# A change to a kernel

A Trainium2 kernel in raw Bass. Each change is traced through the code before it is run; then its result is given, and at the end why.

## The inputs

From the reference program:

~~~python
D_MODEL = 1024
BATCH = 1
SEQ = 256
DEPTH = 1
DEC_BATCH = 1
DEC_SEQ = 1024
PAST_LEN = 512
GRID_W = 64
HEAD_DIM = 64
ATTN_SCALE = HEAD_DIM ** -0.5
EPS = 1e-6
NA_HEADS = 8
NA_WIDTH = NA_HEADS * HEAD_DIM
NA_KH = 8
NA_KW = 16
NA_QCB = 16
NA_KCB = 32
NA_NCB = GRID_W // NA_QCB
WA_Q_HEADS = 8
WA_KV_HEADS = 2
WA_GROUP = WA_Q_HEADS // WA_KV_HEADS
WA_WIDTH = WA_Q_HEADS * HEAD_DIM
WA_KV_WIDTH = WA_KV_HEADS * HEAD_DIM
WINDOW = 128
WA_BLOCK = 128
ROPE_HALF = HEAD_DIM // 2
ROPE_BASE = 10000.0
IN_SPLITS = (NA_WIDTH, NA_WIDTH, NA_WIDTH, NA_WIDTH,
             WA_WIDTH, WA_KV_WIDTH, WA_KV_WIDTH, WA_WIDTH,
             D_MODEL, D_MODEL)
D_IN = 4 * NA_WIDTH + 2 * WA_WIDTH + 2 * WA_KV_WIDTH + 2 * D_MODEL
kernel_name = "hybrid_natten_swa_diffusion_step"
_drawn_inputs = setup_inputs
def setup_inputs(seed: int = 0) -> dict:
    key = jax.random.key(seed)
    ks = jax.random.split(key, 20)
    f32 = jnp.float32
    nrm = lambda k, shp, s: jax.random.normal(k, shp, f32) * s
    return {
        "x_prompt": nrm(ks[0], (BATCH, SEQ, D_MODEL), 1.0),
        "x_sample": nrm(ks[1], (DEC_BATCH, DEC_SEQ, D_MODEL), 1.0),
        "cache_a_k": nrm(ks[2], (DEC_BATCH, DEPTH, PAST_LEN, NA_HEADS, HEAD_DIM), 1.0),
        "cache_a_v": nrm(ks[3], (DEC_BATCH, DEPTH, PAST_LEN, NA_HEADS, HEAD_DIM), 1.0),
        "cache_b_k": nrm(ks[4], (DEC_BATCH, DEPTH, PAST_LEN, WA_KV_HEADS, HEAD_DIM), 1.0),
        "cache_b_v": nrm(ks[5], (DEC_BATCH, DEPTH, PAST_LEN, WA_KV_HEADS, HEAD_DIM), 1.0),
        "c": nrm(ks[6], (DEC_BATCH, D_MODEL), 1.0),
        "c_ctx": nrm(ks[7], (D_MODEL,), 1.0),
        "w_ada": nrm(ks[8], (DEPTH, D_MODEL, 3 * D_MODEL), D_MODEL ** -0.5),
        "b_ada": nrm(ks[9], (DEPTH, 3 * D_MODEL), 0.02),
        "w_in": nrm(ks[10], (DEPTH, D_MODEL, D_IN), D_MODEL ** -0.5),
        "rpb_a": nrm(ks[11], (DEPTH, NA_HEADS, 2 * NA_KH - 1, 2 * NA_KW - 1), 0.1),
        "sink_b": nrm(ks[12], (DEPTH, WA_Q_HEADS), 0.5),
        "w_br_a": nrm(ks[13], (DEPTH, NA_WIDTH, D_MODEL), NA_WIDTH ** -0.5),
        "w_br_b": nrm(ks[14], (DEPTH, WA_WIDTH, D_MODEL), WA_WIDTH ** -0.5),
        "w_out": nrm(ks[15], (DEPTH, D_MODEL, D_MODEL), D_MODEL ** -0.5),
        "final_norm_g": 1.0 + nrm(ks[16], (D_MODEL,), 0.02),
    }
def setup_inputs(seed=0):
    import zlib
    import numpy as np
    out = dict(_drawn_inputs(seed))
    spreads = {}
    factors = {'cache_a_k': 3.364,
     'cache_a_v': 3.015,
     'cache_b_k': 3.808,
     'cache_b_v': 3.406,
     'rpb_a': 64.0,
     'sink_b': 28.856,
     'final_norm_g': 8.197}
    for name, (base, spread) in spreads.items():
        noise = np.random.default_rng([zlib.crc32(name.encode()), seed]).standard_normal(out[name].shape)
        drawn = base * np.exp(spread * noise) if base else spread * noise
        out[name] = __import__('jax').numpy.asarray(drawn.astype(out[name].dtype))
    for name, factor in factors.items():
        out[name] = (out[name] * factor).astype(out[name].dtype)
    return out
~~~

## The kernel

This version passes the check below. Parts that the changes do not touch are left out, as marked.

~~~python
from contextlib import ExitStack
import numpy as np
import concourse.bass as bass
from concourse import mybir
F32 = mybir.dt.float32
F32R = mybir.dt.float32r
ALU = mybir.AluOpType
ACT = mybir.ActivationFunctionType
AX = mybir.AxisListType
P = 128
D = 1024
KD = D // P
LAT, PROMPT = 1024, 256
TOK = LAT + PROMPT
PAST = 512
HD = 64
GRID_W = 64
ROWS = LAT // GRID_W
NA_HEADS, NA_KH, NA_KW = 8, 8, 16
QR, QC = 8, 16
KR, KC = 12, 32
NCB = GRID_W // QC
KC0 = [min(max(j * QC - (KC - QC) // 2, 0), GRID_W - KC) for j in range(NCB)]
BIAS_TYPE = [0, 1, 1, 2]
TYPE_BLOCK = [0, 1, 3]
TYPE_OFF = [KC0[j] - j * QC for j in TYPE_BLOCK]
BR, BC = 16, 48
WINDOW = 128
NB = KR * KC
SW = PAST + NB
PAIRS = 4
EPS = 1e-6
QSCALE = -(HD ** -0.5)
BIG = 1e30
VH = 10
UNIT = 320
UNITS = TOK // UNIT
GROUPS = [(0, 512), (512, 512), (1024, 256)]
GATE_BLOCKS = 24
GPP = 3
STEPS = 10
CHUNKS = [1, 1] + [4] * 8
CHUNK0 = [sum(CHUNKS[:s]) for s in range(STEPS)]
NCHUNK = sum(CHUNKS)
def split_mm(eng, out, lhs, rhs, n_k, begun=None):
    for k in range(n_k):
        for i, (a, b) in enumerate(((0, 0), (0, 1), (1, 0))):
            mm = eng.matmul(out, lhs(a, k), rhs(b, k), start=(k == 0 and i == 0), stop=(k == n_k - 1 and i == 2))
            if begun is not None and k == 0 and i == 0:
                mm.then_inc(begun, 1)
    return mm
def split(eng, hi, lo, src, one, hi_sem, hi_value, lo_sem):
    eng.tensor_tensor(hi, src, one[:, :].to_broadcast(list(src.shape)), ALU.mult).then_inc(hi_sem, 1)
    eng.wait_ge(hi_sem, hi_value)
    eng.tensor_tensor(lo, src, hi.bitcast(F32), ALU.subtract).then_inc(lo_sem, 1)
def startup(nc, io, hm, ident, wv, wkb):
    with ExitStack() as ctx:
        def sb(name, shape, dt=F32):
            return ctx.enter_context(nc.sbuf_tensor(name, shape, dt))
        def ps(name, shape):
            return ctx.enter_context(nc.psum_tensor(name, shape, F32))
        def sem(name):
            return nc.alloc_semaphore(name=name)
        XG = [(0, 4), (4, 4), (8, 2)]
# ... lines 65 to 75 left out
        ss = sb("ss", [P, 12])
        rms = sb("rms", [P, 12])
        rstd = sb("rstd", [P, 12])
        epsc = sb("epsc", [P, 1])
        one = sb("one", [P, 1])
# ... lines 81 to 83 left out
        small_in, ident_in, kraw_in, eps_set = sem("small_in"), sem("ident_in"), sem("kraw_in"), sem("eps_set")
        x_in = [sem(f"x_in{g}") for g in range(3)]
        wada_in = [sem(f"wada_in{i}") for i in range(4)]
        vraw_in = [sem(f"vraw_in{i}") for i in range(2)]
        silu_done, wada_used, mod_row, mod_t, mod_c, mod_ready = (
            sem(n) for n in ("silu_done", "wada_used", "mod_row", "mod_t", "mod_c", "mod_ready"))
        sq_done, rms_done, rstd_done, xn_done, xt_done = (
            sem(n) for n in ("sq_done", "rms_done", "rstd_done", "xn_done", "xt_done"))
        h_done, hi_done, lo_done, v_hi, v_lo, k_hi, k_lo = (
            sem(n) for n in ("h_done", "hi_done", "lo_done", "v_hi", "v_lo", "k_hi", "k_lo"))
        block = ctx.enter_context(nc.Block())
# ... lines 95 to 124 left out
        def _(pool):
            pool.memset(epsc[:, :], EPS).then_inc(eps_set, 1)
            pool.memset(one[:, :], 1.0).then_inc(eps_set, 1)
            pool.wait_ge(eps_set, 2)
            for k in range(KD):
                pool.wait_ge(vraw_in[k % 2], 16 * (k // 2 + 1))
                split(pool, wv[:, 0, k, :], wv[:, 1, k, :], vraw[:, k % 2, :], one, v_hi, k + 1, v_lo)
            pool.wait_ge(kraw_in, 16)
            split(pool, wkb[:, 0, :], wkb[:, 1, :], kraw[:, :], one, k_hi, 1, k_lo)
# ... lines 134 to 163 left out
        def _(pe):
            pe.wait_ge(silu_done, 1)
            for i in range(2 * KD):
                k, half = i // 2, i % 2
                pe.wait_ge(wada_in[i % 4], 16 * (i // 4 + 1))
                for c in range(2):
                    mm = pe.matmul(mod_ps[0:2, 2 * half + c, :], scol[:, k, :], wada[:, i % 4, c * 512:(c + 1) * 512],
                                   start=(k == 0), stop=(k == KD - 1))
                mm.then_inc(wada_used, 1)
            pe.wait_ge(ident_in, 16)
            pe.wait_ge(mod_row, 1)
            for b in range(2 * KD):
                mm = pe.transpose(mod_ps[:, 0, 2 * b:2 * b + 2], modrow[0:2, b * P:(b + 1) * P], ident[0:2, 0:2])
            mm.then_inc(mod_t, 1)
            for i, (g, k) in enumerate(chunks):
                pe.wait_ge(xn_done, XG[g][0] + XG[g][1])
                if i >= 2:
                    pe.wait_ge(h_done, i - 1)
                for t in range(XG[g][1]):
                    mm = pe.transpose(t_ps[:, i % 2, t * P:(t + 1) * P], x[:, g % 2, t, k * P:(k + 1) * P], ident[:, :])
                mm.then_inc(xt_done, 1)
# ... lines 185 to 216 left out
def values(nc, io, hm, wv, wkb):
    with ExitStack() as ctx:
        def sb(name, shape, dt=F32):
            return ctx.enter_context(nc.sbuf_tensor(name, shape, dt))
        def ps(name, shape):
            return ctx.enter_context(nc.psum_tensor(name, shape, F32))
        def sem(name):
            return nc.alloc_semaphore(name=name)
# ... lines 225 to 235 left out
        small_in, table_in, silu_done = sem("v_small_in"), sem("v_table_in"), sem("v_silu")
        wg_in = [sem(f"wg_in{i}") for i in range(2)]
        wg_used, g_row, g_out = sem("wg_used"), sem("g_row"), sem("g_out")
        mm_done, v_hi, v_lo, v_copy = sem("v_mm"), sem("v_hi2"), sem("v_lo2"), sem("v_copy")
# ... lines 240 to 243 left out
        block = ctx.enter_context(nc.Block())
        TT = TOK // P
        NU = 2 * TT
        HW = VH * HD // 2
# ... lines 248 to 305 left out
        def _(act):
            act.wait_ge(small_in, 32)
            act.activation(gsc[:, :, :], gcc[:, :, :], ACT.Silu).then_inc(silu_done, 1)
            for u in range(NU):
                t, n = u // 2, u % 2
                act.wait_ge(mm_done, u + 1)
                if t >= 2 and n == 0:
                    act.wait_ge(v_out[t % 2], 16 * (t // 2))
                if t * P >= LAT:
                    act.activation(vout[:, t - LAT // P, n * HW:(n + 1) * HW], v_ps[:, u % 4, 0:HW], ACT.Copy
                                   ).then_inc(v_copy, 1)
                act.activation(vst[:, t % 2, 5 * n:5 * n + 5, 0:HD],
                               v_ps[:, u % 4, 0:HW].rearrange("p (h c) -> p h c", c=HD), ACT.Copy).then_inc(v_hi, 1)
            for g, (t0, n) in enumerate(GROUPS):
                act.wait_ge(mm_done, NU + g + 1)
                if g == 1:
                    act.wait_ge(k_lo, 1)
                if g == 2:
                    act.wait_ge(k_lo, 2)
                act.activation((rot if g == 2 else raw)[:, 0:n], v_ps[:, (NU + g) % 4, 0:n], ACT.Copy).then_inc(k_raw, 1)
        @block.gpsimd
        def _(pool):
            pool.wait_ge(table_in, 32)
            for g, (t0, n) in enumerate(GROUPS[:2]):
                pool.wait_ge(k_swp, g + 1)
                pool.tensor_tensor(swp[:, :], swp[:, :], sin[:, t0:t0 + n], ALU.mult).then_inc(k_sin, 1)
# ... lines 332 to 360 left out
def pairs(nc, io, hm, ident, branch):
    A = branch == "a"
    with ExitStack() as ctx:
        def sb(name, shape, dt=F32):
            return ctx.enter_context(nc.sbuf_tensor(f"{name}_{branch}", shape, dt))
        def ps(name, shape):
            return ctx.enter_context(nc.psum_tensor(f"{name}_{branch}", shape, F32))
        def sem(name):
            return nc.alloc_semaphore(name=f"{name}_{branch}")
        w = sb("w", [P, 3, 2, D], F32R)
        wraw = sb("wraw", [P, D])
# ... lines 372 to 376 left out
        CH = 2 if A else 1
# ... lines 378 to 385 left out
        one, qscale = sb("one", [P, 1]), sb("qscale", [P, 1])
# ... lines 387 to 410 left out
        PROJ = 2 if A else 1
        TILES = PROJ + GPP
        SLOT = [0, 1, 2, 0, 1] if A else [0, 1, 2, 1]
        NG = PROJ * 3
# ... lines 415 to 418 left out
        w_in, q_in = sem("w_in"), sem("q_in")
        craw_in, w_hi, w_lo = sem("craw_in"), sem("w_hi"), sem("w_lo")
        w_begun, w_scaled = sem("w_begun"), sem("w_scaled")
# ... lines 422 to 429 left out
        esk_done, den_done, r_done, p_done = sem("esk_done"), sem("den_done"), sem("r_done"), sem("p_done")
# ... lines 431 to 436 left out
        nsk_done, ones_set = sem("nsk_done"), sem("ones_set")
        block = ctx.enter_context(nc.Block())
        base = 0 if A else PAIRS
        def grid(ap, r0, nr, c0, ncol):
            return ap[..., 0:LAT].rearrange("p (r c) -> p r c", c=GRID_W)[:, r0:r0 + nr, c0:c0 + ncol]
# ... lines 442 to 707 left out
                def high(s, chunks):
                    for c in chunks:
                        n = CHUNK0[s] + c
                        cols = len(chunk_blocks(s)[c]) * P
                        act.wait_ge(t_done, p * NCHUNK + n + 1)
                        if c == 0:
                            act.wait_ge(pva_done, p * STEPS + s)
                        if c == 2:
                            act.wait_ge(pvb_done, p * (STEPS - 2) + s - 2)
                        act.activation(pt[:, 0, c * 512:c * 512 + cols], t_ps[:, n % 2, 0:cols], ACT.Copy
                                       ).then_inc(hi_done, 1)
# ... lines 719 to 829 left out
                def low(s, chunks):
                    for c in chunks:
                        n = CHUNK0[s] + c
                        cols = len(chunk_blocks(s)[c]) * P
                        dve.wait_ge(hi_done, p * NCHUNK + n + 1)
                        dve.tensor_tensor(pt[:, 1, c * 512:c * 512 + cols], t_ps[:, n % 2, 0:cols],
                                          pt[:, 0, c * 512:c * 512 + cols].bitcast(F32), ALU.subtract).then_inc(lo_done, 1)
# ... lines 837 to 918 left out
def merge(nc, io, mg):
    with ExitStack() as ctx:
        def sb(name, shape, dt=F32):
            return ctx.enter_context(nc.sbuf_tensor(f"{name}_m", shape, dt))
        def sem(name):
            return nc.alloc_semaphore(name=f"{name}_m")
        og = sb("og", [P, 2, KD, TOK], F32R)
        wraw = sb("wraw", [P, 2, D])
        w = sb("w", [P, 2, 2, D], F32R)
        gt = sb("gt", [P, 2, 2, 512])
        tp = sb("tp", [P, 2, 2, 512])
        one = sb("one", [P, 1])
        ones_set = sem("ones_set")
        ya = ctx.enter_context(nc.psum_tensor("ya", [P, 4, 512], F32))
        yb = ctx.enter_context(nc.psum_tensor("yb", [P, 4, 512], F32))
        wraw_in = [sem("wraw_in0"), sem("wraw_in1")]
        gt_in = [sem("gt_in0"), sem("gt_in1")]
        w_hi, w_lo, w_begun = sem("w_hi"), sem("w_lo"), sem("w_begun")
        act_done, prod, summed, hi, lo, y_done = (sem(n) for n in ("act", "prod", "summed", "hi", "lo", "y_done"))
        block = ctx.enter_context(nc.Block())
        PIECES = [(e, t0, n) for e in range(2) for t0, n in GROUPS]
        TURNS = KD // 2
        NP = 6 * TURNS
        @block.sync
        def _(sp):
            def load_w(jj, e):
                sp.wait_ge(w_lo, jj * 2)
                sp.dma_start(wraw[:, e, :], io["w_br"][jj * 2 + e]).then_inc(wraw_in[e], 16)
            with sp.Fori(0, TURNS) as b:
                for n, (e, t0, tn) in enumerate(PIECES):
                    if n < 2:
                        sp.wait_ge(prod, b * 6)
                    else:
                        sp.wait_ge(prod, b * 6 + n - 1)
                    sp.dma_start(gt[:, n % 2, 0, 0:tn], io["o_d"][b * 2 + e, :, t0:t0 + tn]).then_inc(gt_in[n % 2], 16)
                    sp.dma_start(gt[:, n % 2, 1, 0:tn], io["gates_d"][b * 2 + e, :, t0:t0 + tn]).then_inc(gt_in[n % 2], 16)
            with sp.Fori(0, TURNS) as jj:
                for n, (e, t0, tn) in enumerate(PIECES):
                    if n % 3 == 0:
                        load_w(jj, e)
                    if n < 2:
                        sp.wait_ge(prod, NP + jj * 12)
                    else:
                        sp.wait_ge(prod, NP + jj * 12 + 2 * (n - 1))
                    for which in range(2):
                        sp.dma_start(gt[:, n % 2, which, 0:tn],
                                     io["gates_d"][jj * 2 + (8 + 8 * which + e), :, t0:t0 + tn]).then_inc(gt_in[n % 2], 16)
        @block.scalar
        def _(act):
            with act.Fori(0, TURNS) as b:
                for n, (e, t0, tn) in enumerate(PIECES):
                    act.wait_ge(gt_in[n % 2], (b * 3 + n // 2 + 1) * 32)
                    act.activation(gt[:, n % 2, 1, 0:tn], gt[:, n % 2, 1, 0:tn], ACT.Silu).then_inc(act_done, 1)
            with act.Fori(0, TURNS) as jj:
                for n, (e, t0, tn) in enumerate(PIECES):
                    act.wait_ge(gt_in[n % 2], (jj * 3 + n // 2 + 1 + NP // 2) * 32)
                    act.activation(gt[:, n % 2, :, 0:tn], gt[:, n % 2, :, 0:tn], ACT.Sigmoid).then_inc(act_done, 1)
                    act.wait_ge(summed, jj * 6 + n + 1)
                    act.activation(mg[:, 0, jj * 2 + e, t0:t0 + tn], tp[:, n % 2, 0, 0:tn], ACT.Copy).then_inc(hi, 1)
        @block.gpsimd
        def _(pool):
            pool.memset(one[:, :], 1.0).then_inc(ones_set, 1)
            pool.wait_ge(ones_set, 1)
            with pool.Fori(0, TURNS) as b:
                for n, (e, t0, tn) in enumerate(PIECES):
                    pool.wait_ge(hi, b * 6 + n + 1)
                    pool.tensor_tensor(og[:, 1, b * 2 + e, t0:t0 + tn], tp[:, n % 2, 0, 0:tn],
                                       og[:, 0, b * 2 + e, t0:t0 + tn].bitcast(F32), ALU.subtract).then_inc(lo, 1)
            with pool.Fori(0, TURNS) as jj:
                for e in range(2):
                    pool.wait_ge(wraw_in[e], (jj + 1) * 16)
                    pool.wait_ge(w_begun, jj * 2 + e)
                    split(pool, w[:, e, 0, :], w[:, e, 1, :], wraw[:, e, :], one, w_hi, jj * 2 + e + 1, w_lo)
                for n, (e, t0, tn) in enumerate(PIECES):
                    pool.wait_ge(hi, NP + jj * 6 + n + 1)
                    pool.tensor_tensor(mg[:, 1, jj * 2 + e, t0:t0 + tn], tp[:, n % 2, 0, 0:tn],
                                       mg[:, 0, jj * 2 + e, t0:t0 + tn].bitcast(F32), ALU.subtract).then_inc(lo, 1)
        @block.tensor
        def _(pe):
            pe.wait_ge(lo, NP)
            with pe.Fori(0, TURNS) as jj:
                for n, (e, t0, tn) in enumerate(PIECES):
                    if n % 3 == 0:
                        pe.wait_ge(w_lo, jj * 2 + e + 1)
                    pe.wait_ge(prod, NP + jj * 12 + (2 * (n - 3) if n > 3 else 0))
                    for br, y in ((0, ya), (1, yb)):
                        split_mm(pe, y[:, n % 4, 0:tn], lambda a, k: w[:, e, a, (4 * br + k) * P:(4 * br + k + 1) * P],
                                 lambda b, k: og[:, b, 4 * br + k, t0:t0 + tn], 4,
                                 w_begun if n % 3 == 0 and br == 0 else None).then_inc(y_done, 1)
        @block.vector
        def _(dve):
            with dve.Fori(0, TURNS) as b:
                for n, (e, t0, tn) in enumerate(PIECES):
                    dve.wait_ge(act_done, b * 6 + n + 1)
                    if n < 2:
                        dve.wait_ge(lo, b * 6)
                    else:
                        dve.wait_ge(lo, b * 6 + n - 1)
                    dve.tensor_tensor(tp[:, n % 2, 0, 0:tn], gt[:, n % 2, 0, 0:tn], gt[:, n % 2, 1, 0:tn], ALU.mult
                                      ).then_inc(prod, 1)
                    dve.wait_ge(prod, b * 6 + n + 1)
                    dve.tensor_copy(og[:, 0, b * 2 + e, t0:t0 + tn], tp[:, n % 2, 0, 0:tn]).then_inc(hi, 1)
            with dve.Fori(0, TURNS) as jj:
                for n, (e, t0, tn) in enumerate(PIECES):
                    dve.wait_ge(act_done, NP + jj * 6 + n + 1)
                    dve.wait_ge(y_done, (jj * 6 + n) * 2 + 2)
                    if n < 2:
                        dve.wait_ge(lo, NP + jj * 6)
                    else:
                        dve.wait_ge(lo, NP + jj * 6 + n - 1)
                    for br, y in ((0, ya), (1, yb)):
                        dve.tensor_tensor(tp[:, n % 2, br, 0:tn], y[:, n % 4, 0:tn], gt[:, n % 2, br, 0:tn], ALU.mult
                                          ).then_inc(prod, 1)
                    dve.wait_ge(prod, NP + (jj * 6 + n) * 2 + 2)
                    dve.tensor_tensor(tp[:, n % 2, 0, 0:tn], tp[:, n % 2, 0, 0:tn], tp[:, n % 2, 1, 0:tn], ALU.add
                                      ).then_inc(summed, 1)
def output(nc, io, mg):
    with ExitStack() as ctx:
        def sb(name, shape, dt=F32):
            return ctx.enter_context(nc.sbuf_tensor(f"{name}_o", shape, dt))
        def sem(name):
            return nc.alloc_semaphore(name=f"{name}_o")
        wraw = sb("wraw", [P, 2, D])
        w = sb("w", [P, 2, KD, D], F32R)
        x = sb("x", [P, 2, D])
        y = sb("y", [P, 2, D])
        gate = sb("gate", [P, 2 * D])
        gain = sb("gain", [P, D])
        sq = sb("sq", [P, D])
        ss, rms, rstd = sb("ss", [P, 2]), sb("rms", [P, 2]), sb("rstd", [P, 2])
        epsc = sb("eps", [P, 1])
        y_ps = ctx.enter_context(nc.psum_tensor("y_ps", [P, 4, D], F32))
        wraw_in = [sem("wraw_in0"), sem("wraw_in1")]
        x_in = [sem("x_in0"), sem("x_in1")]
        y_out = [sem("y_out0"), sem("y_out1")]
        rows_in, eps_set, w_hi, w_lo, mm_done, gated, res, sq_done, rms_done, r_done, y_done = (
            sem(n) for n in ("rows_in", "eps_set", "w_hi", "w_lo", "mm", "gated", "res", "sq", "rms", "r", "y"))
        block = ctx.enter_context(nc.Block())
        TT = TOK // P
        TURNS = TT // 2
        @block.sync
        def _(sp):
            for k in range(KD):
                if k >= 2:
                    sp.wait_ge(w_lo, k - 1)
                sp.dma_start(wraw[:, k % 2, :], io["w_out"][:, k, :]).then_inc(wraw_in[k % 2], 16)
            sp.dma_start(gate[:, :], io["gate_d"].rearrange("a b -> (a b)").rearrange("(o n) -> o n", o=1).to_broadcast([P, 2 * D])
                         ).then_inc(rows_in, 16)
            sp.dma_start(gain[:, :], io["gain"].to_broadcast([P, D])).then_inc(rows_in, 16)
            with sp.Fori(0, TURNS) as i:
                for e in range(2):
                    sp.wait_ge(res, i * 2)
                    sp.dma_start(x[:, e, :], io["x"][bass.ds(i * 256 + e * P, P), :]).then_inc(x_in[e], 16)
                for e in range(2):
                    sp.wait_ge(y_done, i * 2 + e + 1)
                    sp.dma_start(io["y"][bass.ds(i * 256 + e * P, P), :], y[:, e, :]).then_inc(y_out[e], 16)
            sp.wait_ge(y_out[0], TURNS * 16)
            sp.wait_ge(y_out[1], TURNS * 16)
        @block.gpsimd
        def _(pool):
            pool.memset(epsc[:, :], EPS).then_inc(eps_set, 1)
            with pool.Fori(0, TURNS) as i:
                for e in range(2):
                    pool.wait_ge(x_in[e], (i + 1) * 16)
                    pool.wait_ge(gated, i * 2 + e + 1)
                    pool.tensor_tensor(y[:, e, :], y[:, e, :], x[:, e, :], ALU.add).then_inc(res, 1)
        @block.tensor
        def _(pe):
            for t in range(TT):
                if t == 0:
                    pe.wait_ge(w_lo, KD)
                if t >= 4:
                    pe.wait_ge(gated, t - 3)
                for n in range(2):
                    mm = split_mm(pe, y_ps[:, t % 4, n * 512:(n + 1) * 512], lambda a, k: mg[:, a, k, t * P:(t + 1) * P],
                                  lambda b, k: w[:, b, k, n * 512:(n + 1) * 512], KD)
                mm.then_inc(mm_done, 1)
        @block.scalar
        def _(act):
            for k in range(KD):
                act.wait_ge(wraw_in[k % 2], 16 * (k // 2 + 1))
                act.activation(w[:, 0, k, :], wraw[:, k % 2, :], ACT.Copy).then_inc(w_hi, 1)
            act.wait_ge(eps_set, 1)
            with act.Fori(0, TURNS) as i:
                for e in range(2):
                    act.wait_ge(res, i * 2 + e + 1)
                    act.wait_ge(r_done, i * 2)
                    act.activation(sq[:, :], y[:, e, :], ACT.Square, accum_out=ss[:, e:e + 1]).then_inc(sq_done, 1)
                    act.wait_ge(sq_done, i * 2 + e + 1)
                    act.activation(rms[:, e:e + 1], ss[:, e:e + 1], ACT.Sqrt, bias=epsc[:, 0:1], scale=1.0 / D
                                   ).then_inc(rms_done, 1)
        @block.vector
        def _(dve):
            for k in range(KD):
                dve.wait_ge(w_hi, k + 1)
                dve.tensor_tensor(w[:, 1, k, :], wraw[:, k % 2, :], w[:, 0, k, :].bitcast(F32), ALU.subtract
                                  ).then_inc(w_lo, 1)
            dve.wait_ge(rows_in, 32)
            with dve.Fori(0, TURNS) as i:
                for e in range(2):
                    dve.wait_ge(mm_done, i * 2 + e + 1)
                    dve.wait_ge(y_out[e], i * 16)
                    dve.tensor_tensor(y[:, e, :], y_ps[:, bass.ds((i % 2) * 2 + e, 1), :].rearrange("p a b -> p (a b)"),
                                      gate[:, bass.ds((i // 4) * D, D)], ALU.mult).then_inc(gated, 1)
                for e in range(2):
                    dve.wait_ge(rms_done, i * 2 + e + 1)
                    dve.reciprocal(rstd[:, e:e + 1], rms[:, e:e + 1]).then_inc(r_done, 1)
                    dve.wait_ge(r_done, i * 2 + e + 1)
                    dve.scalar_tensor_tensor(out=y[:, e, :], in0=y[:, e, :], scalar=rstd[:, e:e + 1], in1=gain[:, :],
                                             op0=ALU.mult, op1=ALU.mult).then_inc(y_done, 1)
def build(nc, io):
    before = nc.snapshot_sems()
    with ExitStack() as ctx:
        hm = ctx.enter_context(nc.sbuf_tensor("h", [P, 2, KD, TOK], F32R))
        ident = ctx.enter_context(nc.sbuf_tensor("ident_sb", [P, P], F32))
        with ExitStack() as first:
            wv = first.enter_context(nc.sbuf_tensor("wv", [P, 2, KD, VH * HD], F32R))
            wkb = first.enter_context(nc.sbuf_tensor("wkb", [P, 2, D], F32R))
# ... lines 1137 to 1142 left out
    with ExitStack() as ctx:
        mg = ctx.enter_context(nc.sbuf_tensor("mg", [P, 2, KD, TOK], F32R))
        merge(nc, io, mg)
        output(nc, io, mg)
def constants():
# ... lines 1148 to 1163 left out
    half = HD // 2
# ... lines 1165 to 1169 left out
    c["cos"] = np.tile(np.concatenate([cos, cos], 1).reshape(HD, LAT), (2, 1))
    c["sin"] = np.tile(np.concatenate([-sin, sin], 1).reshape(HD, LAT), (2, 1))
# ... lines 1172 to 1202 left out
SCRATCH = {"v_d": [TOK, VH * 2 * HD], "kb_d": [2, 2, HD, TOK], "gates_d": [GATE_BLOCKS, P, TOK],
           "o_d": [KD, P, TOK], "gate_d": [2, D]}
OUTS = {"y": [TOK, D], "new_ak": [PAIRS, P, PROMPT], "new_av": [PROMPT, 8 * HD], "new_bk": [P, PROMPT],
        "new_bv": [PROMPT, 2 * HD]}
def kernel(**inputs):
# ... lines 1208 to 1211 left out
    io = {}
    for name, a in arrays.items():
        io[name[3:]] = nc.dram_tensor(name, list(a.shape), mybir.dt.from_np(a.dtype), kind="ExternalInput").ap()
    for name, shape in SCRATCH.items():
        io[name] = nc.dram_tensor(name, shape, F32, kind="Internal").ap()
    for name, shape in OUTS.items():
        io[name] = nc.dram_tensor(name, shape, F32, kind="ExternalOutput").ap()
# ... lines 1219 to 1226 left out
~~~

## The check

Each version is built for the chip and then run in the instruction-level simulator with its race detector on. The run must end, and the outputs must be finite and agree with the reference within bounds. A version can fail by a data race, a semaphore race, a deadlock, NaN or inf, wrong values, a read of memory that it has not written, or a refusal by the build. The simulator fills memory that was never written with NaN and refuses most reads of bytes that still belong to an earlier tile.

## Change 1, to the kernel above

~~~diff
--- before.py
+++ after.py
@@ -916,216 +916,279 @@
                     if s > 0:
                         low(s - 1, range(2, CHUNKS[s - 1]))
                 add_halves(STEPS - 1)
-def merge(nc, io, mg):
+def finish(nc, io):
     with ExitStack() as ctx:
         def sb(name, shape, dt=F32):
-            return ctx.enter_context(nc.sbuf_tensor(f"{name}_m", shape, dt))
+            return ctx.enter_context(nc.sbuf_tensor(f"{name}_f", shape, dt))
         def sem(name):
-            return nc.alloc_semaphore(name=f"{name}_m")
-        og = sb("og", [P, 2, KD, TOK], F32R)
-        wraw = sb("wraw", [P, 2, D])
-        w = sb("w", [P, 2, 2, D], F32R)
-        gt = sb("gt", [P, 2, 2, 512])
-        tp = sb("tp", [P, 2, 2, 512])
-        one = sb("one", [P, 1])
-        ones_set = sem("ones_set")
-        ya = ctx.enter_context(nc.psum_tensor("ya", [P, 4, 512], F32))
-        yb = ctx.enter_context(nc.psum_tensor("yb", [P, 4, 512], F32))
-        wraw_in = [sem("wraw_in0"), sem("wraw_in1")]
-        gt_in = [sem("gt_in0"), sem("gt_in1")]
-        w_hi, w_lo, w_begun = sem("w_hi"), sem("w_lo"), sem("w_begun")
-        act_done, prod, summed, hi, lo, y_done = (sem(n) for n in ("act", "prod", "summed", "hi", "lo", "y_done"))
+            return nc.alloc_semaphore(name=f"{name}_f")
+        CT = 256
+        CHUNKS_ = TOK // CT
+        PIECES = 4
+        GSLOTS = 4
+        wb = sb("wb", [P, 2, KD, D], F32R)
+        wo = sb("wo", [P, 2, KD, D], F32R)
+        og = sb("og", [P, 2, KD, CT], F32R)
+        oz = sb("oz", [P, 2, 2, 2, CT])
+        gt = sb("gt", [P, GSLOTS, 2, CT])
+        tp = sb("tp", [P, 2, 2, CT])
+        mg = sb("mg", [P, 2, KD, CT], F32R)
+        x, y = sb("x", [P, 2, D]), sb("y", [P, 2, D])
+        gate, gain = sb("gate", [P, D]), sb("gain", [P, D])
+        ss, rms, rstd = sb("ss", [P, 2]), sb("rms", [P, 2]), sb("rstd", [P, 2])
+        epsc = sb("eps", [P, 1])
+        b_ps = ctx.enter_context(nc.psum_tensor("b_ps", [P, 2, 2, 512], F32))
+        y_ps = ctx.enter_context(nc.psum_tensor("y_ps", [P, 2, D], F32))
+        w_in = [sem(f"w_in{s}") for s in range(4)]
+        w_hi, w_lo_dve, w_lo_pool = sem("w_hi"), sem("w_lo_dve"), sem("w_lo_pool")
+        oz_in = [sem("oz_in0"), sem("oz_in1")]
+        silu_done, og_prod, og_hi, og_lo = (sem(n) for n in ("silu", "og_prod", "og_hi", "og_lo"))
+        gt_in = [sem(f"gt_in{s}") for s in range(GSLOTS)]
+        sig_done, b_done, b_prod, summed, mg_hi, mg_lo = (
+            sem(n) for n in ("sig", "b_done", "b_prod", "summed", "mg_hi", "mg_lo"))
+        x_in, y_out = [sem("x_in0"), sem("x_in1")], [sem("y_out0"), sem("y_out1")]
+        gate_in, gain_in, eps_set = sem("gate_in"), sem("gain_in"), sem("eps_set")
+        y_mm, gated, res, sq_done, rms_done, r_done, y_done = (
+            sem(n) for n in ("y_mm", "gated", "res", "sq", "rms", "r", "y"))
         block = ctx.enter_context(nc.Block())
-        PIECES = [(e, t0, n) for e in range(2) for t0, n in GROUPS]
-        TURNS = KD // 2
-        NP = 6 * TURNS
+        WT = 2 * KD
+        DVE_TILES = [m for m in range(WT) if m < KD or m % 2 == 0]
+        POOL_TILES = [m for m in range(WT) if m not in DVE_TILES]
+        AHEAD = 3
+        EXTRA = [[3], [4], [5], [6], [7, 8], [9, 10], [11, 12], [13, 14, 15]]
+        def raw_w(m):
+            return (x, y)[m % 4 // 2][:, m % 2, :]
+        def parts(m):
+            w = wb if m < KD else wo
+            return w[:, 0, m % KD, :], w[:, 1, m % KD, :]
+        def wait_split(eng, m):
+            if m in DVE_TILES:
+                eng.wait_ge(w_lo_dve, DVE_TILES.index(m) + 1)
+            else:
+                eng.wait_ge(w_lo_pool, POOL_TILES.index(m) + 1)
+        def turns(eng, body):
+            body(0, True, False)
+            with eng.Fori(1, CHUNKS_ - 1) as i:
+                body(i, False, False)
+            body(CHUNKS_ - 1, False, True)
         @block.sync
         def _(sp):
-            def load_w(jj, e):
-                sp.wait_ge(w_lo, jj * 2)
-                sp.dma_start(wraw[:, e, :], io["w_br"][jj * 2 + e]).then_inc(wraw_in[e], 16)
-            with sp.Fori(0, TURNS) as b:
-                for n, (e, t0, tn) in enumerate(PIECES):
-                    if n < 2:
-                        sp.wait_ge(prod, b * 6)
+            def load_w(m):
+                if m >= 4:
+                    wait_split(sp, m - 4)
+                src = io["w_br"][m] if m < KD else io["w_out"][:, m - KD, :]
+                sp.dma_start(raw_w(m), src).then_inc(w_in[m % 4], 16)
+            def load_oz(i, n):
+                tok = bass.ds(i * CT, CT)
+                srcs = [io[d][2 * n:2 * n + 2, :, tok].rearrange("b p t -> p b t") for d in ("o_d", "gates_d")]
+                if not (isinstance(i, int) and i == 0 and n < 2):
+                    sp.wait_ge(og_lo, i * PIECES + n - 1)
+                for which in range(2):
+                    sp.dma_start(oz[:, n % 2, which, :, :], srcs[which]).then_inc(oz_in[n % 2], 16)
+            def load_gt(i, j):
+                src = io["gates_d"][8:24, :, bass.ds(i * CT, CT)].rearrange("(w j) p t -> j p w t", w=2)[j]
+                if not (isinstance(i, int) and i == 0 and j < GSLOTS):
+                    sp.wait_ge(b_prod, i * 2 * KD + 2 * (j - GSLOTS + 1))
+                sp.dma_start(gt[:, j % GSLOTS, :, :], src).then_inc(gt_in[j % GSLOTS], 16)
+            load_oz(0, 0)
+            load_oz(0, 1)
+            load_w(0)
+            load_w(1)
+            load_oz(0, 2)
+            load_oz(0, 3)
+            for j in range(GSLOTS):
+                load_gt(0, j)
+                load_w(j + 2)
+            def body(i, first, last):
+                for j in range(GSLOTS, KD):
+                    if first:
+                        load_w(2 * j - 2)
+                        load_w(2 * j - 1)
+                    load_gt(i, j)
+                if first:
+                    load_w(WT - 2)
+                    load_w(WT - 1)
+                    sp.dma_start(gain[:, :], io["gain"].to_broadcast([P, D])).then_inc(gain_in, 16)
+                if not last:
+                    load_oz(i + 1, 0)
+                    load_oz(i + 1, 1)
+                for e in range(2):
+                    src = io["x"][bass.ds(i * CT + e * P, P), :]
+                    if first:
+                        wait_split(sp, WT - 1 - e)
+                        wait_split(sp, WT - 3 - e)
                     else:
-                        sp.wait_ge(prod, b * 6 + n - 1)
-                    sp.dma_start(gt[:, n % 2, 0, 0:tn], io["o_d"][b * 2 + e, :, t0:t0 + tn]).then_inc(gt_in[n % 2], 16)
-                    sp.dma_start(gt[:, n % 2, 1, 0:tn], io["gates_d"][b * 2 + e, :, t0:t0 + tn]).then_inc(gt_in[n % 2], 16)
-            with sp.Fori(0, TURNS) as jj:
-                for n, (e, t0, tn) in enumerate(PIECES):
-                    if n % 3 == 0:
-                        load_w(jj, e)
-                    if n < 2:
-                        sp.wait_ge(prod, NP + jj * 12)
-                    else:
-                        sp.wait_ge(prod, NP + jj * 12 + 2 * (n - 1))
-                    for which in range(2):
-                        sp.dma_start(gt[:, n % 2, which, 0:tn],
-                                     io["gates_d"][jj * 2 + (8 + 8 * which + e), :, t0:t0 + tn]).then_inc(gt_in[n % 2], 16)
+                        sp.wait_ge(sq_done, i * 2 + e - 1)
+                    sp.dma_start(x[:, e, :], src).then_inc(x_in[e], 16)
+                stream = io["gate_d"][bass.ds(i // (LAT // CT), 1), :].to_broadcast([P, D])
+                if not first:
+                    sp.wait_ge(gated, i * 4)
+                sp.dma_start(gate[:, :], stream).then_inc(gate_in, 16)
+                if not last:
+                    load_oz(i + 1, 2)
+                    load_oz(i + 1, 3)
+                    for j in range(GSLOTS):
+                        load_gt(i + 1, j)
+                for e in range(2):
+                    dst = io["y"][bass.ds(i * CT + e * P, P), :]
+                    sp.wait_ge(y_done, i * 2 + e + 1)
+                    sp.dma_start(dst, y[:, e, :]).then_inc(y_out[e], 16)
+            turns(sp, body)
+            sp.wait_ge(y_out[0], CHUNKS_ * 16)
+            sp.wait_ge(y_out[1], CHUNKS_ * 16)
         @block.scalar
         def _(act):
-            with act.Fori(0, TURNS) as b:
-                for n, (e, t0, tn) in enumerate(PIECES):
-                    act.wait_ge(gt_in[n % 2], (b * 3 + n // 2 + 1) * 32)
-                    act.activation(gt[:, n % 2, 1, 0:tn], gt[:, n % 2, 1, 0:tn], ACT.Silu).then_inc(act_done, 1)
-            with act.Fori(0, TURNS) as jj:
-                for n, (e, t0, tn) in enumerate(PIECES):
-                    act.wait_ge(gt_in[n % 2], (jj * 3 + n // 2 + 1 + NP // 2) * 32)
-                    act.activation(gt[:, n % 2, :, 0:tn], gt[:, n % 2, :, 0:tn], ACT.Sigmoid).then_inc(act_done, 1)
-                    act.wait_ge(summed, jj * 6 + n + 1)
-                    act.activation(mg[:, 0, jj * 2 + e, t0:t0 + tn], tp[:, n % 2, 0, 0:tn], ACT.Copy).then_inc(hi, 1)
+            def silu(i, n):
+                act.wait_ge(oz_in[n % 2], (i * (PIECES // 2) + n // 2 + 1) * 32)
+                act.activation(oz[:, n % 2, 1, :, :], oz[:, n % 2, 1, :, :], ACT.Silu).then_inc(silu_done, 1)
+            def high(m):
+                act.wait_ge(w_in[m % 4], (m // 4 + 1) * 16)
+                act.activation(parts(m)[0], raw_w(m), ACT.Copy).then_inc(w_hi, 1)
+            def sigmoid(i, j):
+                act.wait_ge(gt_in[j % GSLOTS], (i * (KD // GSLOTS) + j // GSLOTS + 1) * 16)
+                act.activation(gt[:, j % GSLOTS, :, :], gt[:, j % GSLOTS, :, :], ACT.Sigmoid).then_inc(sig_done, 1)
+            silu(0, 0)
+            silu(0, 1)
+            high(0)
+            silu(0, 2)
+            silu(0, 3)
+            high(1)
+            high(2)
+            act.wait_ge(eps_set, 1)
+            def body(i, first, last):
+                sigmoid(i, 0)
+                for j in range(KD):
+                    if j + 1 < KD:
+                        sigmoid(i, j + 1)
+                    act.wait_ge(summed, i * KD + j + 1)
+                    act.activation(mg[:, 0, j, :], tp[:, j % 2, 0, :], ACT.Copy).then_inc(mg_hi, 1)
+                    if first:
+                        for m in EXTRA[j]:
+                            high(m)
+                if not last:
+                    for n in range(PIECES):
+                        silu(i + 1, n)
+                for e in range(2):
+                    act.wait_ge(res, i * 4 + 2 * e + 2)
+                    act.activation(x[:, e, :], y[:, e, :], ACT.Square, accum_out=ss[:, e:e + 1]).then_inc(sq_done, 1)
+                    act.wait_ge(sq_done, i * 2 + e + 1)
+                    if not first:
+                        act.wait_ge(r_done, i * 2 + e - 1)
+                    act.activation(rms[:, e:e + 1], ss[:, e:e + 1], ACT.Sqrt, bias=epsc[:, 0:1], scale=1.0 / D
+                                   ).then_inc(rms_done, 1)
+            turns(act, body)
         @block.gpsimd
         def _(pool):
-            pool.memset(one[:, :], 1.0).then_inc(ones_set, 1)
-            pool.wait_ge(ones_set, 1)
-            with pool.Fori(0, TURNS) as b:
-                for n, (e, t0, tn) in enumerate(PIECES):
-                    pool.wait_ge(hi, b * 6 + n + 1)
-                    pool.tensor_tensor(og[:, 1, b * 2 + e, t0:t0 + tn], tp[:, n % 2, 0, 0:tn],
-                                       og[:, 0, b * 2 + e, t0:t0 + tn].bitcast(F32), ALU.subtract).then_inc(lo, 1)
-            with pool.Fori(0, TURNS) as jj:
-                for e in range(2):
-                    pool.wait_ge(wraw_in[e], (jj + 1) * 16)
-                    pool.wait_ge(w_begun, jj * 2 + e)
-                    split(pool, w[:, e, 0, :], w[:, e, 1, :], wraw[:, e, :], one, w_hi, jj * 2 + e + 1, w_lo)
-                for n, (e, t0, tn) in enumerate(PIECES):
-                    pool.wait_ge(hi, NP + jj * 6 + n + 1)
-                    pool.tensor_tensor(mg[:, 1, jj * 2 + e, t0:t0 + tn], tp[:, n % 2, 0, 0:tn],
-                                       mg[:, 0, jj * 2 + e, t0:t0 + tn].bitcast(F32), ALU.subtract).then_inc(lo, 1)
+            def og_low(i, n):
+                pool.wait_ge(og_hi, i * PIECES + n + 1)
+                pool.tensor_tensor(og[:, 1, 2 * n:2 * n + 2, :], oz[:, n % 2, 0, :, :],
+                                   og[:, 0, 2 * n:2 * n + 2, :].bitcast(F32), ALU.subtract).then_inc(og_lo, 1)
+            pool.memset(epsc[:, :], EPS).then_inc(eps_set, 1)
+            for n in range(PIECES):
+                og_low(0, n)
+            def body(i, first, last):
+                for j in range(KD):
+                    pool.wait_ge(b_prod, (i * KD + j) * 2 + 2)
+                    pool.tensor_tensor(tp[:, j % 2, 0, :], tp[:, j % 2, 0, :], tp[:, j % 2, 1, :], ALU.add
+                                       ).then_inc(summed, 1)
+                    pool.wait_ge(mg_hi, i * KD + j + 1)
+                    pool.tensor_tensor(mg[:, 1, j, :], tp[:, j % 2, 0, :], mg[:, 0, j, :].bitcast(F32), ALU.subtract
+                                       ).then_inc(mg_lo, 1)
+                    if first:
+                        for m in EXTRA[j]:
+                            if m in POOL_TILES:
+                                pool.wait_ge(w_hi, m + 1)
+                                hi, lo = parts(m)
+                                pool.tensor_tensor(lo, raw_w(m), hi.bitcast(F32), ALU.subtract).then_inc(w_lo_pool, 1)
+                if not last:
+                    for n in range(PIECES):
+                        og_low(i + 1, n)
+            turns(pool, body)
         @block.tensor
         def _(pe):
-            pe.wait_ge(lo, NP)
-            with pe.Fori(0, TURNS) as jj:
-                for n, (e, t0, tn) in enumerate(PIECES):
-                    if n % 3 == 0:
-                        pe.wait_ge(w_lo, jj * 2 + e + 1)
-                    pe.wait_ge(prod, NP + jj * 12 + (2 * (n - 3) if n > 3 else 0))
-                    for br, y in ((0, ya), (1, yb)):
-                        split_mm(pe, y[:, n % 4, 0:tn], lambda a, k: w[:, e, a, (4 * br + k) * P:(4 * br + k + 1) * P],
-                                 lambda b, k: og[:, b, 4 * br + k, t0:t0 + tn], 4,
-                                 w_begun if n % 3 == 0 and br == 0 else None).then_inc(y_done, 1)
+            def body(i, first, last):
+                for j in range(KD):
+                    if first:
+                        wait_split(pe, j)
+                    for br in range(2):
+                        if j == 0:
+                            pe.wait_ge(og_lo, i * PIECES + 2 * br + 2)
+                        if not (first and j < 2):
+                            pe.wait_ge(b_prod, 2 * (i * KD + j - 2) + br + 1)
+                        split_mm(pe, b_ps[:, j % 2, br, 0:CT],
+                                 lambda a, k: wb[:, a, j, (4 * br + k) * P:(4 * br + k + 1) * P],
+                                 lambda b, k: og[:, b, 4 * br + k, :], 4).then_inc(b_done, 1)
+                for e in range(2):
+                    for n in range(2):
+                        if not first:
+                            pe.wait_ge(gated, i * 4 + 2 * e + n - 3)
+                        for k in range(KD):
+                            if e == 0 and n == 0:
+                                pe.wait_ge(mg_lo, i * KD + k + 1)
+                                if first:
+                                    wait_split(pe, KD + k)
+                            for q, (a, b) in enumerate(((0, 0), (0, 1), (1, 0))):
+                                mm = pe.matmul(y_ps[:, e, n * 512:(n + 1) * 512], mg[:, a, k, e * P:(e + 1) * P],
+                                               wo[:, b, k, n * 512:(n + 1) * 512],
+                                               start=(k == 0 and q == 0), stop=(k == KD - 1 and q == 2))
+                        mm.then_inc(y_mm, 1)
+            turns(pe, body)
         @block.vector
         def _(dve):
-            with dve.Fori(0, TURNS) as b:
-                for n, (e, t0, tn) in enumerate(PIECES):
-                    dve.wait_ge(act_done, b * 6 + n + 1)
-                    if n < 2:
-                        dve.wait_ge(lo, b * 6)
-                    else:
-                        dve.wait_ge(lo, b * 6 + n - 1)
-                    dve.tensor_tensor(tp[:, n % 2, 0, 0:tn], gt[:, n % 2, 0, 0:tn], gt[:, n % 2, 1, 0:tn], ALU.mult
-                                      ).then_inc(prod, 1)
-                    dve.wait_ge(prod, b * 6 + n + 1)
-                    dve.tensor_copy(og[:, 0, b * 2 + e, t0:t0 + tn], tp[:, n % 2, 0, 0:tn]).then_inc(hi, 1)
-            with dve.Fori(0, TURNS) as jj:
-                for n, (e, t0, tn) in enumerate(PIECES):
-                    dve.wait_ge(act_done, NP + jj * 6 + n + 1)
-                    dve.wait_ge(y_done, (jj * 6 + n) * 2 + 2)
-                    if n < 2:
-                        dve.wait_ge(lo, NP + jj * 6)
-                    else:
-                        dve.wait_ge(lo, NP + jj * 6 + n - 1)
-                    for br, y in ((0, ya), (1, yb)):
-                        dve.tensor_tensor(tp[:, n % 2, br, 0:tn], y[:, n % 4, 0:tn], gt[:, n % 2, br, 0:tn], ALU.mult
-                                          ).then_inc(prod, 1)
-                    dve.wait_ge(prod, NP + (jj * 6 + n) * 2 + 2)
-                    dve.tensor_tensor(tp[:, n % 2, 0, 0:tn], tp[:, n % 2, 0, 0:tn], tp[:, n % 2, 1, 0:tn], ALU.add
-                                      ).then_inc(summed, 1)
-def output(nc, io, mg):
-    with ExitStack() as ctx:
-        def sb(name, shape, dt=F32):
-            return ctx.enter_context(nc.sbuf_tensor(f"{name}_o", shape, dt))
-        def sem(name):
-            return nc.alloc_semaphore(name=f"{name}_o")
-        wraw = sb("wraw", [P, 2, D])
-        w = sb("w", [P, 2, KD, D], F32R)
-        x = sb("x", [P, 2, D])
-        y = sb("y", [P, 2, D])
-        gate = sb("gate", [P, 2 * D])
-        gain = sb("gain", [P, D])
-        sq = sb("sq", [P, D])
-        ss, rms, rstd = sb("ss", [P, 2]), sb("rms", [P, 2]), sb("rstd", [P, 2])
-        epsc = sb("eps", [P, 1])
-        y_ps = ctx.enter_context(nc.psum_tensor("y_ps", [P, 4, D], F32))
-        wraw_in = [sem("wraw_in0"), sem("wraw_in1")]
-        x_in = [sem("x_in0"), sem("x_in1")]
-        y_out = [sem("y_out0"), sem("y_out1")]
-        rows_in, eps_set, w_hi, w_lo, mm_done, gated, res, sq_done, rms_done, r_done, y_done = (
-            sem(n) for n in ("rows_in", "eps_set", "w_hi", "w_lo", "mm", "gated", "res", "sq", "rms", "r", "y"))
-        block = ctx.enter_context(nc.Block())
-        TT = TOK // P
-        TURNS = TT // 2
-        @block.sync
-        def _(sp):
-            for k in range(KD):
-                if k >= 2:
-                    sp.wait_ge(w_lo, k - 1)
-                sp.dma_start(wraw[:, k % 2, :], io["w_out"][:, k, :]).then_inc(wraw_in[k % 2], 16)
-            sp.dma_start(gate[:, :], io["gate_d"].rearrange("a b -> (a b)").rearrange("(o n) -> o n", o=1).to_broadcast([P, 2 * D])
-                         ).then_inc(rows_in, 16)
-            sp.dma_start(gain[:, :], io["gain"].to_broadcast([P, D])).then_inc(rows_in, 16)
-            with sp.Fori(0, TURNS) as i:
+            def gate_o(i, n):
+                dve.wait_ge(silu_done, i * PIECES + n + 1)
+                dve.tensor_tensor(oz[:, n % 2, 0, :, :], oz[:, n % 2, 0, :, :], oz[:, n % 2, 1, :, :], ALU.mult
+                                  ).then_inc(og_prod, 1)
+                dve.wait_ge(og_prod, i * PIECES + n + 1)
+                if n == 0 and not (isinstance(i, int) and i == 0):
+                    dve.wait_ge(b_done, i * 2 * KD)
+                dve.tensor_copy(og[:, 0, 2 * n:2 * n + 2, :], oz[:, n % 2, 0, :, :]).then_inc(og_hi, 1)
+            def low(m):
+                dve.wait_ge(w_hi, m + 1)
+                hi, lo = parts(m)
+                dve.tensor_tensor(lo, raw_w(m), hi.bitcast(F32), ALU.subtract).then_inc(w_lo_dve, 1)
+            gate_o(0, 0)
+            gate_o(0, 1)
+            low(0)
+            gate_o(0, 2)
+            gate_o(0, 3)
+            low(1)
+            low(2)
+            def body(i, first, last):
+                for j in range(KD):
+                    dve.wait_ge(sig_done, i * KD + j + 1)
+                    if not (first and j < 2):
+                        dve.wait_ge(mg_lo, i * KD + j - 1)
+                    for br in range(2):
+                        dve.wait_ge(b_done, (i * KD + j) * 2 + br + 1)
+                        dve.tensor_tensor(tp[:, j % 2, br, :], b_ps[:, j % 2, br, 0:CT], gt[:, j % GSLOTS, br, :], ALU.mult
+                                          ).then_inc(b_prod, 1)
+                    if first:
+                        for m in EXTRA[j]:
+                            if m in DVE_TILES:
+                                low(m)
+                if not last:
+                    for n in range(PIECES):
+                        gate_o(i + 1, n)
+                if first:
+                    dve.wait_ge(gain_in, 16)
+                dve.wait_ge(gate_in, (i + 1) * 16)
                 for e in range(2):
-                    sp.wait_ge(res, i * 2)
-                    sp.dma_start(x[:, e, :], io["x"][bass.ds(i * 256 + e * P, P), :]).then_inc(x_in[e], 16)
-                for e in range(2):
-                    sp.wait_ge(y_done, i * 2 + e + 1)
-                    sp.dma_start(io["y"][bass.ds(i * 256 + e * P, P), :], y[:, e, :]).then_inc(y_out[e], 16)
-            sp.wait_ge(y_out[0], TURNS * 16)
-            sp.wait_ge(y_out[1], TURNS * 16)
-        @block.gpsimd
-        def _(pool):
-            pool.memset(epsc[:, :], EPS).then_inc(eps_set, 1)
-            with pool.Fori(0, TURNS) as i:
-                for e in range(2):
-                    pool.wait_ge(x_in[e], (i + 1) * 16)
-                    pool.wait_ge(gated, i * 2 + e + 1)
-                    pool.tensor_tensor(y[:, e, :], y[:, e, :], x[:, e, :], ALU.add).then_inc(res, 1)
-        @block.tensor
-        def _(pe):
-            for t in range(TT):
-                if t == 0:
-                    pe.wait_ge(w_lo, KD)
-                if t >= 4:
-                    pe.wait_ge(gated, t - 3)
-                for n in range(2):
-                    mm = split_mm(pe, y_ps[:, t % 4, n * 512:(n + 1) * 512], lambda a, k: mg[:, a, k, t * P:(t + 1) * P],
-                                  lambda b, k: w[:, b, k, n * 512:(n + 1) * 512], KD)
-                mm.then_inc(mm_done, 1)
-        @block.scalar
-        def _(act):
-            for k in range(KD):
-                act.wait_ge(wraw_in[k % 2], 16 * (k // 2 + 1))
-                act.activation(w[:, 0, k, :], wraw[:, k % 2, :], ACT.Copy).then_inc(w_hi, 1)
-            act.wait_ge(eps_set, 1)
-            with act.Fori(0, TURNS) as i:
-                for e in range(2):
-                    act.wait_ge(res, i * 2 + e + 1)
-                    act.wait_ge(r_done, i * 2)
-                    act.activation(sq[:, :], y[:, e, :], ACT.Square, accum_out=ss[:, e:e + 1]).then_inc(sq_done, 1)
-                    act.wait_ge(sq_done, i * 2 + e + 1)
-                    act.activation(rms[:, e:e + 1], ss[:, e:e + 1], ACT.Sqrt, bias=epsc[:, 0:1], scale=1.0 / D
-                                   ).then_inc(rms_done, 1)
-        @block.vector
-        def _(dve):
-            for k in range(KD):
-                dve.wait_ge(w_hi, k + 1)
-                dve.tensor_tensor(w[:, 1, k, :], wraw[:, k % 2, :], w[:, 0, k, :].bitcast(F32), ALU.subtract
-                                  ).then_inc(w_lo, 1)
-            dve.wait_ge(rows_in, 32)
-            with dve.Fori(0, TURNS) as i:
-                for e in range(2):
-                    dve.wait_ge(mm_done, i * 2 + e + 1)
-                    dve.wait_ge(y_out[e], i * 16)
-                    dve.tensor_tensor(y[:, e, :], y_ps[:, bass.ds((i % 2) * 2 + e, 1), :].rearrange("p a b -> p (a b)"),
-                                      gate[:, bass.ds((i // 4) * D, D)], ALU.mult).then_inc(gated, 1)
-                for e in range(2):
+                    dve.wait_ge(x_in[e], (i + 1) * 16)
+                    if not first:
+                        dve.wait_ge(y_out[e], i * 16)
+                    for n in range(2):
+                        half = slice(n * 512, (n + 1) * 512)
+                        dve.wait_ge(y_mm, i * 4 + 2 * e + n + 1)
+                        dve.tensor_tensor(y[:, e, half], y_ps[:, e, half], gate[:, half], ALU.mult).then_inc(gated, 1)
+                        dve.wait_ge(gated, i * 4 + 2 * e + n + 1)
+                        dve.tensor_tensor(y[:, e, half], y[:, e, half], x[:, e, half], ALU.add).then_inc(res, 1)
                     dve.wait_ge(rms_done, i * 2 + e + 1)
                     dve.reciprocal(rstd[:, e:e + 1], rms[:, e:e + 1]).then_inc(r_done, 1)
                     dve.wait_ge(r_done, i * 2 + e + 1)
                     dve.scalar_tensor_tensor(out=y[:, e, :], in0=y[:, e, :], scalar=rstd[:, e:e + 1], in1=gain[:, :],
                                              op0=ALU.mult, op1=ALU.mult).then_inc(y_done, 1)
+            turns(dve, body)
 def build(nc, io):
     before = nc.snapshot_sems()
     with ExitStack() as ctx:
@@ -1140,10 +1203,7 @@
         nc.clear_and_free_semaphores(nc.allocated_since(before))
         nc.all_engine_barrier()
         pairs(nc, io, hm, ident, "b")
-    with ExitStack() as ctx:
-        mg = ctx.enter_context(nc.sbuf_tensor("mg", [P, 2, KD, TOK], F32R))
-        merge(nc, io, mg)
-        output(nc, io, mg)
+    finish(nc, io)
 def constants():
     c = {"ident": np.eye(P, dtype=np.float32)}
     qr, qc = np.arange(P) // QC, np.arange(P) % QC
~~~

### Trace

1. Hunks in order.
- `merge` and `output` become `finish(nc, io)`, which runs over five token chunks (`CT = 256`, `CHUNKS_ = 5`).
- SBUF: `wb`, `wo`, `og`, `oz`, `gt`, `tp`, `mg`, `x`, `y`, `gate`, `gain` and small columns. PSUM: `b_ps` and `y_ps`. There are 37 semaphores in place of 31.
- Helpers: `raw_w`, `parts`, `wait_split`, and `turns` (chunk 0, a loop over 1..3, chunk 4).
- sync: loads of weights, o and gates, x and the gate row; y stores.
- scalar: Silu, Sigmoid, high halves, Square, Sqrt. gpsimd: low halves, the branch sum. tensor: both products. vector: gating, low halves, the normalised result.
- `build` drops the full-size `mg` and calls `finish` outside the stack that held `hm`.

2. Space. The large tensors per partition are `wb` 65536, `wo` 65536, `og` 16384, `oz` 8192, `gt` 8192, `tp` 4096, `mg` 16384, `x` 8192, `y` 8192, `gate` 4096, `gain` 4096. They sum to 208896. The columns are `ss`, `rms`, `rstd` at 8 each and `epsc` at 4, so 28, giving 208924. Even at 32 bytes each the total is 209024. The Trainium skill's SBUF page gives about 208 KiB usable, or 212992, leaving about 3.9 KiB. `hm` is out of scope. PSUM: `b_ps` 8192 plus `y_ps` 8192 is 16384, exactly eight banks. Both fit.

3. Weight slots. `raw_w(m)` maps m%4 to x0, x1, y0, y1. `load_w(m)` waits for the split of m-4, and that split waits `w_hi` of its own tile, so both readers are finished. `DVE_TILES` is 0..8, 10, 12, 14 and `POOL_TILES` is 9, 11, 13, 15. Issue order on each engine follows these lists, and scalar calls `high` in the order 0..15, so `w_hi` m+1 names tile m. `w_in[m % 4]` at 16*(m//4+1) has one load in flight per slot.

4. Does the first x load overwrite a raw weight? x[:,0] last held tile 12 and x[:,1] tile 13. For e=0 the waits are `wait_split(sp, 15)` and `wait_split(sp, 13)`, both on `w_lo_pool` (4, then 3). Neither names tile 12, whose low half is vector's. The path must be indirect. Vector issues `low(12)` in `EXTRA[6]`, then the j=7 products, which bring `b_prod` to 16. gpsimd at j=7 waits `b_prod` 16 before its tiles 13 and 15. So `w_lo_pool` 4 follows a vector instruction later than `low(12)`. The skill calls the vector queue strict FIFO and says the next op does not start until the pipe empties, but it also says unheld ops may start earlier. A read in `low(12)` still outstanding after two later products and two engine hops is not plausible. Scalar's read of tile 12 is covered by `w_hi` 16. For e=1, tile 13 was already waited for. This is ordered only through queue order, and remains the weakest link.

5. Can vector write y[:,1] while gpsimd reads tile 15 there? The write waits `x_in[1]`, issued after sync passed `w_lo_pool` 4. For y[:,0], tile 14 was read by vector itself after `w_hi` 15, and the write waits `y_mm` 1, whose matmul PE issues after `wait_split(pe, 14)`. Closed.

6. oz ring. `load_oz(i, n)` waits `og_lo` i*4+n-1. For (0,2) that is 1, for (1,0) 3, for (4,3) 18: each is the count after the piece two earlier. `silu` waits (i*2+n//2+1)*32, two full DMAs with nothing later in flight on that semaphore. `gate_o` waits `silu_done`, then its own `og_prod` before copying.

7. og reuse. For chunk 1, piece 0 waits `b_done` 16, all chunk 0 branch products; pieces 1 to 3 follow on vector. gpsimd's low write follows `og_hi`. PE waits `og_lo` i*4+2 for br 0 and i*4+4 for br 1, covering blocks 0..3 and 4..7.

8. gt ring. `load_gt(0,4)` waits `b_prod` 2, (1,0) waits 16-6=10 (piece 4 of chunk 0), (4,7) waits 64+8=72, the count after piece 35. All match. The sigmoid wait is (i*2+j//4+1)*16. The source `(w j)` with w=2 gives blocks 8+j and 16+j, the old `8 + 8 * which + e`.

9. tp, mg and banks. Vector at j waits `mg_lo` i*8+j-1, piece j-2's end. The gpsimd add waits both products; its subtraction reads the sum after `summed`, scalar's copy and `mg_hi`. `b_ps[:, j % 2, br]` is one bank each; PE waits 2*(i*8+j-2)+br+1, exactly that bank's earlier read. For `y_ps`, chunk 1, e=0, n=0 waits `gated` 1; chunk 4, e=1, n=1 waits 16. Same bank, previous chunk.

10. Is mg overwritten by scalar for chunk 1 while PE still reads chunk 0? Scalar waits `summed` 9, after `b_done` 17 and 18, matmuls issued after every chunk 0 y matmul. The skill states that matmuls complete in program order. Closed.

11. Tail. Square writes x[:,e] after `res` i*4+2e+2, both halves added. The next x load waits `sq_done` i*2+e-1: for i=1, e=0 that is 1. Sqrt reads `ss` after `sq_done` and rewrites `rms` after `r_done` i*2+e-1. The final multiply waits `rms_done`, so Square has read y and both adds have finished. The y rewrite waits `y_out[e]` i*16. `gate` reloads after `gated` i*4; row i//4 is 0 for 0..3 and 1 for 4. `gain_in` and `eps_set` are waited for before first use.

12. Deadlock in chunk 0. Before the body, vector splits 0, 1, 2, which needs high(2), issued ahead of scalar's body. sync needs splits 2, 3 before gt 4, then 4, 5 before gt 5, 6, 7 before gt 6, and 8, 9 before gt 7. Scalar asks for gt 4 at j=3, gt 5 at j=4, gt 6 at j=5, gt 7 at j=6. Splits 3, 5, 7, 9 come at j=0, 2, 4, 5, each before the request. high(7) and high(8) at j=4 need loads 7 and 8, freed by splits 3 and 4. high(12) at j=6 needs split 8, from j=4. Loads 14, 15 need splits 10, 11, from j=5 and 6, before high(14) and high(15) at j=7. No cycle.

13. Deadlock between chunks. Vector does `gate_o(i+1, 0..3)` before its y work. sync reaches oz pieces 2, 3 after the x load (`sq_done` of chunk i-1) and gate load (`gated` i*4), both earlier work. The y store comes after all those loads. In chunk 4 the `last` flag removes every i+1 load and its consumers together; the final waits are 80 each.

14. Values and operands. Weight layouts and product halves match the old code. gpsimd touches no PSUM, and each vector instruction has at most one PSUM input. Token slices reach 1280, the tensor's end. How `pairs` closes its `o_d` stores, and the rest of `build`, are left out.

15. Weighing. No printed count is wrong. The riskiest new access is the x[:,0] load over tile 12; `pool.wait_ge(b_prod, (i * KD + j) * 2 + 2)` at j=7, ahead of tile 15's split, carries vector's progress to sync. Were that order not credited, a data race would be the failure. A pass is the forecast.

Verdict before the run: it passes the check (chance of passing: 82 in 100).

### Result

The version passed the check.

## Why change 1 passed

A near version deadlocked:

~~~text
DeadlockException: Deadlock detected!
simulate(): machine quiescent with 31 timeline(s) still parked — deadlock:
  core 0 I-6031: parked on SemWait { wait: SyncWait { sync_type: semaphore, id: 156, ant_name: Some("w_lo_dve_f"), wait_mode: sem_ge_imm, wait_value: Some(7), wait_reg: None }, receive_overhead_ns: 0 }
  core 0 I-6291: parked on SemWait { wait: SyncWait { sync_type: semaphore, id: 164, ant_name: Some("gt_in0_f"), wait_mode: sem_ge_imm, wait_value: Some(32), wait_reg: None }, receive_overhead_ns: 8 }
[cut]
~~~

From that version to this one:

~~~diff
--- before.py
+++ after.py
@@ -956,5 +956,5 @@
         POOL_TILES = [m for m in range(WT) if m not in DVE_TILES]
         AHEAD = 3
-        EXTRA = [[3], [4], [5], [6, 8], [7, 9], [10, 11], [12, 13], [14, 15]]
+        EXTRA = [[3], [4], [5], [6], [7, 8], [9, 10], [11, 12], [13, 14, 15]]
         def raw_w(m):
             return (x, y)[m % 4 // 2][:, m % 2, :]
@@ -1003,10 +1003,10 @@
                 for j in range(GSLOTS, KD):
                     if first:
-                        load_w(j + 2)
-                        load_w(j + 6)
+                        load_w(2 * j - 2)
+                        load_w(2 * j - 1)
                     load_gt(i, j)
                 if first:
-                    for m in range(KD + 6, WT):
-                        load_w(m)
+                    load_w(WT - 2)
+                    load_w(WT - 1)
                     sp.dma_start(gain[:, :], io["gain"].to_broadcast([P, D])).then_inc(gain_in, 16)
                 if not last:
~~~

The easiest place to break is the first chunk's mix of weight loads and gate loads on sync. `load_w(m)` waits for the split of m-4. Scalar calls `sigmoid(i, j + 1)` before the `high(m)` of turn j.

At j=4 this version issues `load_w(2 * j - 2)` and `load_w(2 * j - 1)`, tiles 6 and 7. They need splits 2 and 3, done before the body and in turn 0. Gate load 4 then depends on nothing that comes after scalar's request for it in turn 3.

The near version issued `load_w(j + 6)` there, tile 10. It waits for split 6, the seventh entry of `DVE_TILES`: I-6031 on `w_lo_dve_f` at 7. Split 6 needs `high(6)` from its `EXTRA[3]`, after `sigmoid(0, 4)`. That waits for gate load 4, queued behind tile 10: I-6291 on `gt_in0_f` at 32, (0 + 1 + 1) * 16. The cycle is closed.

The new `EXTRA` follows the new load order. Splits 3, 5, 7 and 9 fall in turns 0, 2, 4 and 5; gates 4 to 7 are asked for in turns 3 to 6.

The rule comes from the code and the message: a queue's wait must not depend on work behind something that the same queue issues later.

The trace in hindsight. The forecast was right. Step 12 decided it: it runs sync's weight loads against scalar's gate requests and finds splits 3, 5, 7 and 9 at j=0, 2, 4 and 5. That is the place where the near version hung, though step 15 ranks the x[:,0] load as riskier.



The result settles the space sum of step 2 for the builder, and the doubt of step 4 for the race detector. `wait_split(sp, 15)` covers tile 12 only through `b_prod` 16, so for the chip step 4 rests on its judgement that an outstanding read is "not plausible" (not run). Step 14 names `pairs` and the rest of `build` as left out.

To carry over. When one queue interleaves two streams of loads into reused slots, find for each wait which engine's work frees the slot, and check that this work does not sit behind a request for a load that the same queue issues later.
